# A change to a kernel

A Trainium2 kernel in Tile for eight cores. Each change is traced through the code before it is run; then its result is given, and at the end why.

## The inputs

From the reference program:

~~~python
D_MODEL = 1024
BATCH = 1
SEQ = 512
DEPTH = 1
CHUNK = 64
Q_BLOCK = 128
SB_HEADS = 8
SB_HEAD_DIM = 64
SB_WIDTH = SB_HEADS * SB_HEAD_DIM
RET_HEADS = 4
RET_KEY_DIM = 128
RET_VALUE_DIM = 128
RET_QK_WIDTH = RET_HEADS * RET_KEY_DIM
RET_V_WIDTH = RET_HEADS * RET_VALUE_DIM
D_FF = 4 * D_MODEL
RMS_EPS = 1e-6
GN_EPS = 1e-5
ROPE_BASE = 10000.0
SPLIT_SIZES = (SB_WIDTH, SB_WIDTH, SB_WIDTH,
               RET_QK_WIDTH, RET_QK_WIDTH, RET_V_WIDTH, RET_V_WIDTH,
               D_MODEL, D_MODEL)
SPLIT_POINTS = tuple(int(p) for p in np.cumsum(SPLIT_SIZES)[:-1])
W_IN_COLS = int(sum(SPLIT_SIZES))
kernel_name = "sandwich_macaron_stickbreak_retention_hybrid"
_drawn_inputs = setup_float32
def setup_float32(seed: int = 0) -> dict:
    key = jax.random.key(0)
    ks = jax.random.split(key, 20)
    def dense(k, fan_in, fan_out):
        return jax.random.normal(k, (DEPTH, fan_in, fan_out), jnp.float32) * fan_in ** -0.5
    def gain(k):
        return 1.0 + 0.02 * jax.random.normal(k, (DEPTH, D_MODEL), jnp.float32)
    return {
        "x": jax.random.normal(ks[0], (BATCH, SEQ, D_MODEL), jnp.float32),
        "g_ffn1_pre": gain(ks[1]),
        "g_ffn1_post": gain(ks[2]),
        "w_ffn1_gate": dense(ks[3], D_MODEL, D_FF),
        "w_ffn1_up": dense(ks[4], D_MODEL, D_FF),
        "w_ffn1_down": dense(ks[5], D_FF, D_MODEL),
        "g_mix_pre": gain(ks[6]),
        "w_in": dense(ks[7], D_MODEL, W_IN_COLS),
        "w_proj_sb": dense(ks[8], SB_WIDTH, D_MODEL),
        "w_proj_ret": dense(ks[9], RET_V_WIDTH, D_MODEL),
        "w_out": dense(ks[10], D_MODEL, D_MODEL),
        "g_mix_post": gain(ks[11]),
        "g_ffn2_pre": gain(ks[12]),
        "g_ffn2_post": gain(ks[13]),
        "w_ffn2_gate": dense(ks[14], D_MODEL, D_FF),
        "w_ffn2_up": dense(ks[15], D_MODEL, D_FF),
        "w_ffn2_down": dense(ks[16], D_FF, D_MODEL),
    }
def setup_float32(seed=0):
    import zlib
    import numpy as np
    out = dict(_drawn_inputs(seed))
    spreads = {}
    factors = {'g_ffn1_pre': 2.904,
     'g_ffn1_post': 4.391,
     'g_mix_post': 11.022,
     'g_ffn2_pre': 19.849,
     'g_ffn2_post': 33.831}
    for name, (base, spread) in spreads.items():
        noise = np.random.default_rng([zlib.crc32(name.encode()), seed]).standard_normal(out[name].shape)
        drawn = base * np.exp(spread * noise) if base else spread * noise
        out[name] = __import__('jax').numpy.asarray(drawn.astype(out[name].dtype))
    for name, factor in factors.items():
        out[name] = (out[name] * factor).astype(out[name].dtype)
    return out
def setup_inputs():
    return {k: jnp.asarray(v).astype(jnp.bfloat16) for k, v in setup_float32(0).items()}
~~~

## The kernel

This version passes the check below. Lines that stand in the diff are not repeated here, as marked.

~~~python
from contextlib import ExitStack
import ml_dtypes
import numpy as np
import concourse.bass as bass
from concourse import mybir
BF = mybir.dt.bfloat16
F32 = mybir.dt.float32
AF = mybir.ActivationFunctionType
OP = mybir.AluOpType
M8 = ("core_a", "core_b", "hbm")
GROUPS = [list(range(8))]
# ... lines 12 to 17 stand in the diff
    return {
        "w_ffn1_gate": col, "w_ffn1_up": col, "w_ffn1_down": row,
        "w_ffn2_gate": col, "w_ffn2_up": col, "w_ffn2_down": row,
        "w_proj_sb": col, "w_proj_ret": col, "w_out": row,
    }
def _tables():
    bf = ml_dtypes.bfloat16
    p = np.arange(128)
    ident = np.eye(128)
    rot = np.zeros((128, 128))
    rot[np.arange(64) + 64, np.arange(64)] = -1.0
    rot[np.arange(64), np.arange(64) + 64] = 1.0
    hide = np.where(p[None, :] >= p[:, None], -1e30, 0.0)
    sel = np.zeros((128, 2, 32))
    for q2 in range(2):
        sel[p, q2, q2 * 16 + p % 16] = 1.0
    small = np.concatenate([rot, hide, sel.reshape(128, -1)], 1)
    grp = (p[:, None] % 16 == p[None, :] % 16).astype(np.float32) / 1024.0
    pos = np.arange(512)
    inv = 10000.0 ** (-(np.arange(64) / 64.0))
    ang = inv[:, None] * pos[None, :]
    cos = np.concatenate([np.cos(ang)] * 2, 0)
    sin = np.concatenate([np.sin(ang)] * 2, 0)
    per = np.zeros((8, 128, 256 + NB * 384))
    for core in range(8):
        head, par = core // 2, core % 2
        lg = np.log(1.0 - 2.0 ** (-5.0 - head))
        c = np.arange(64)
        for w in range(4):
            d = (3 - w) * 128 + par * 64 + c[None, :] - p[:, None]
            per[core, :, w * 64:(w + 1) * 64] = np.where(d >= 0, np.exp(np.maximum(d, 0) * lg), 0.0)
        for t in range(NB):
            b = 256 + t * 384
            qp = t * 128 + par * 64 + c
            kp = t * 128 + p
            sc = 128.0 ** -0.5
            per[core, :, b:b + 192] = np.concatenate([cos[:, qp], cos[:, kp] * sc], 1)
            per[core, :, b + 192:b + 384] = np.concatenate([sin[:, qp], sin[:, kp] * sc], 1)
    return ident.astype(bf), small.astype(bf), grp, per.astype(bf)
def kernel(tc, ins, outs):
    nc = tc.nc
    ident_np, small_np, grp_np, per_np = _tables()
    ident_d = nc.inline_tensor(ident_np, name="kident")
    small_d = nc.inline_tensor(small_np, name="ksmall")
    grp_d = nc.inline_tensor(grp_np, name="kgrp")
    per_d = nc.inline_tensor(per_np, name="kper")
    pid = nc.sync.partition_id()
    par64 = (nc.vector.partition_id() % 2) * 64
    hd128 = (pid // 2) * 128
    sb64 = pid * 64
# ... lines 68 to 76 stand in the diff
            if after is not None:
                tc.add_manual_dep(
                    d.ins, after.ins.name,
                    mybir.DependencyInfo(mybir.DependencyClass.Sync, mybir.DependencyReason.DATA),
                    reason="keeps loads out of the exchanges' way")
            return d
        xt = [cst.tile([128, 1024], BF, name=f"xt{t}") for t in range(NB)]
        xrows = ins["x"][0].rearrange("(t p) d -> t p d", p=128)
        load(xt[0][:], xrows[0])
        ident_t = cst.tile([128, 128], BF, name="ident")
# ... lines 87 to 100 stand in the diff
        for t in range(NB):
            nc.gpsimd.memset(left[:, t, (t + 1) * 128:(t + 1) * 128 + 1], 1.0)
        def ffn_weights(i):
            wg = [cst.tile([128, 2, 512], BF, name=f"wg{i}_{c}") for c in range(4)]
            wu = [cst.tile([128, 2, 512], BF, name=f"wu{i}_{c}") for c in range(4)]
            wd = [cst.tile([128, 2, 1024], BF, name=f"wd{i}_{c}", tag=f"wd{c}") for c in range(2)]
            g = ins[f"w_ffn{i}_gate"][0].rearrange("(c k p) f -> c p k f", c=4, p=128)
            u = ins[f"w_ffn{i}_up"][0].rearrange("(c k p) f -> c p k f", c=4, p=128)
            d = ins[f"w_ffn{i}_down"][0].rearrange("(c k p) f -> c p k f", c=2, p=128)
            def gu(c, after=None):
                load(wg[c][:], g[c], after)
                load(wu[c][:], u[c])
            def down(c, after=None):
                load(wd[c][:], d[c], after)
            return (wg, wu, wd), gu, down
        W = {}
        W[1], gu1, down1 = ffn_weights(1)
        W[2], gu2, down2 = ffn_weights(2)
        for c in range(4):
            gu1(c)
        load(xt[2][:], xrows[2])
        for c in range(2):
            down1(c)
        load(xt[3][:], xrows[3])
        win = ins["w_in"][0].rearrange("(k p) f -> p k f", p=128)
        wsb = cst.tile([128, 8, 128], BF, name="wsb")
        wv = cst.tile([128, 8, 192], BF, name="wv")
        wqr = cst.tile([128, 8, 128], BF, name="wqr")
        wkr = cst.tile([128, 8, 128], BF, name="wkr")
        wgr = cst.tile([128, 8, 128], BF, name="wgr")
        wgt = cst.tile([128, 8, 2, 128], BF, name="wgt")
        per = cst.tile([128, per_np.shape[2]], BF, name="per")
        decay = per[:, 0:256].rearrange("p (w c) -> p w c", w=4)
        wps = cst.tile([128, 8, 128], BF, name="wps")
        wpr = cst.tile([128, 4, 128], BF, name="wpr")
        wo = cst.tile([128, 1024], BF, name="wo")
        small = cst.tile([128, small_np.shape[1]], BF, name="small")
        rot, hide = small[:, 0:128], small[:, 128:256]
        sel = small[:, 256:320].rearrange("p (q m) -> p q m", q=2)
        grp = cst.tile([128, 128], F32, name="grp")
        gpost = cst.tile([128, 3, 128], BF, name="gpost")
        xown = cst.tile([128, NB, 128], BF, name="xown")
        xv = ins["x"][0].rearrange("(t S s) (q c) -> S q s t c", t=NB, S=8, q=8)
        def own(*qs):
            for q in qs:
                load(xown[q * 16:(q + 1) * 16], xv[bass.ds(pid, 1), q].squeeze(0))
        load(wsb[:, :, 0:64], win[:, :, bass.ds(sb64, 64)])
        load(small[:], small_d[:, :])
        load(wsb[:, :, 64:128], win[:, :, bass.ds(sb64 + 512, 64)])
        load(grp[:], grp_d[:, :])
        for j, n in enumerate(("g_ffn1_post", "g_mix_post", "g_ffn2_post")):
            load(gpost[:, j, :], ins[n][0].rearrange("(q c) -> q c", q=8).unsqueeze(1).broadcast_to([8, 16, 128]))
        load(wkr[:], win[:, :, bass.ds(hd128 + 2048, 128)])
        own(0, 1, 2)
        load(wqr[:], win[:, :, bass.ds(hd128 + 1536, 128)])
        own(3, 4, 5)
        load(wv[:, :, 0:64], win[:, :, bass.ds(sb64 + 1024, 64)])
        own(6, 7)
        def loads_1(a):
            load(wv[:, :, 64:192], win[:, :, bass.ds(hd128 + 2560, 128)], a)
            load(per[:], per_d[bass.ds(pid, 1)].squeeze(0))
        def loads_2(a):
            load(wgr[:], win[:, :, bass.ds(hd128 + 3072, 128)], a)
        def loads_3(a):
            load(wgt[:, :, 0, :], win[:, :, bass.ds(pid * 128 + 3584, 128)], a)
            load(wgt[:, :, 1, :], win[:, :, bass.ds(pid * 128 + 4608, 128)])
        def loads_4(a):
            ps_v = ins["w_proj_sb"][0].rearrange("(r d) c -> d r c", d=64)
            load(wps[0:64], ps_v, a)
            load(wps[64:128], ps_v)
# ... lines 171 to 188 stand in the diff
        def exchange(src, view=lambda a: a, **kw):
            i = len(used)
            used.append(i)
# ... lines 192 to 517 stand in the diff
~~~

## The check

Each version is built for the chip and then run in the instruction-level simulator with its race detector on. The run must end, and the outputs must be finite and agree with the reference within bounds. A version can fail by a data race, a semaphore race, a deadlock, NaN or inf, wrong values, a read of memory that it has not written, or a refusal by the build. The simulator fills memory that was never written with NaN and refuses most reads of bytes that still belong to an earlier tile. Tile gives a tile its slot at its first write; tiles of one tag take their slots in the order in which the code first writes them, while other ready work may be reordered; a deadlock over slots is found when the kernel is built.

## Change 1, to the kernel above

~~~diff
--- before.py
+++ after.py
@@ -12,6 +12,17 @@
 RMS_EPS = 1e-6
 GN_EPS = 1e-5
 NB = 4
+ORDER = (
+    "nrm.0 nrm.1 pt.0 pt.0 h.0 pt.1 pt.1 h.0 h.0 h.0 h.1 h.0 h.0 h.1 h.0 nrm.2 h.0 h.1 h.1 h.1 nrm.3 "
+    "gains.0 h.1 pt.2 h.1 d.0 h.1 e.0 pt.3 pt.3 d.1 pt.2 e.1 h.2 h.3 h.2 h.2 h.2 h.3 s.0 h.2 h.2 r.0 h.2 "
+    "h.3 s.1 h.2 L1.0 h.3 q.0 h.3 r.1 h.3 h.3 h.3 p.0 d.2 e.2 q.1 L2.0 d.3 e.3 p.1 pq.0 L3.0 L4.0 L5.0 "
+    "L6.0 L7.0 L8.0 L9.0 L10.0 L11.0 s.2 z.0 r.2 pv.0 kq.0 s.3 pq.1 q.2 wt.0 r.3 pp.0 z.1 pr.0 kq.1 pv.1 "
+    "q.3 rs.0 pr.1 wt.1 ga.0 ga.1 gb.1 pp.1 gb.0 p.2 r2.0 p.3 rs.1 r2.1 po.0 po.1 pq.2 pq.3 gb.3 z.2 kq.2 "
+    "z.3 kq.3 pv.3 pr.2 pv.2 pr.3 gb.2 pp.3 pm.1 wt.2 ga.2 pp.2 ga.3 wt.3 pm.0 po2.1 rs.3 rs.2 po2.0 r2.3 "
+    "r2.2 s.1 r.1 po.3 s.0 po.2 r.0 q.1 pm.3 p.1 pm.2 q.0 po2.3 po2.2 p.0 h.1 h.1 h.1 h.1 h.1 h.1 s.2 h.1 "
+    "h.1 r.2 h.0 h.0 h.0 h.0 h.0 q.2 h.0 s.3 h.0 h.0 r.3 p.2 d.1 e.1 d.0 q.3 e.0 h.2 h.2 p.3 h.2 h.2 h.2 "
+    "h.2 h.2 s.0 h.2 h.3 h.3 fin.0 s.1 h.3 h.3 h.3 d.2 e.2 fin.1 h.3 h.3 h.3 d.3 s.2 e.3 fin.2 s.3 fin.3"
+).split()
 def input_shard_spec():
     col = (None, None, M8)
     row = (None, M8, None)
@@ -68,9 +79,9 @@
     with ExitStack() as es:
         cst = es.enter_context(tc.sbuf_pool(name="cst", bufs=1))
         wk = es.enter_context(tc.sbuf_pool(name="wk", bufs=2))
-        psA = es.enter_context(tc.psum_pool(name="psA", bufs=4))
-        psD = es.enter_context(tc.psum_pool(name="psD", bufs=2))
-        psS = es.enter_context(tc.psum_pool(name="psS", bufs=2))
+        ps = es.enter_context(tc.psum_pool(name="ps", bufs=8))
+        def bank(shape, dt=F32):
+            return ps.tile(shape, dt, name="bank", tag="bank")
         es.enter_context(tc.manual_schedule(engines={mybir.EngineType.PE, mybir.EngineType.SP}))
         def load(out, in_, after=None):
             d = nc.sync.dma_start(out=out, in_=in_)
@@ -87,14 +98,14 @@
         load(ident_t[:], ident_d[:, :])
         ident = ident_t[:]
         load(xt[1][:], xrows[1])
-        gr = cst.tile([24, 128], BF, name="gr")
-        for j, n in enumerate(("g_ffn1_pre", "g_mix_pre", "g_ffn2_pre")):
-            nc.scalar.dma_start(out=gr[j * 8:(j + 1) * 8, :], in_=ins[n][0].rearrange("(k p) -> k p", p=128))
         heat = cst.tile([128, 128], BF, name="heat")
         nc.vector.memset(heat[:], 0.0)
         warm = cst.tile([128, 1], F32, name="warm")
         nc.vector.memset(warm[:], 0.0)
         nc.scalar.activation(warm[:], warm[:], AF.Sigmoid)
+        gr = cst.tile([24, 128], BF, name="gr")
+        for j, n in enumerate(("g_ffn1_pre", "g_mix_pre", "g_ffn2_pre")):
+            nc.scalar.dma_start(out=gr[j * 8:(j + 1) * 8, :], in_=ins[n][0].rearrange("(k p) -> k p", p=128))
         nh = cst.tile([128, 1], F32, name="nh")
         nc.gpsimd.memset(nh[:], -0.5)
         left = cst.tile([128, NB, 513], F32, name="left")
@@ -171,18 +182,19 @@
         def loads_5(a):
             load(wpr[:], ins["w_proj_ret"][0].rearrange("(r d) c -> d r c", d=128), a)
             load(wo[:], ins["w_out"][0])
-        dummy = psS.tile([128, 512], F32, name="dummy", tag="S")
+        pe = []
+        def mm(*a, **k):
+            pe[:] = [nc.tensor.matmul(*a, **k)]
+        def tr(*a):
+            pe[:] = [nc.tensor.transpose(*a)]
+        dummy = bank([128, 512])
         for _ in range(34):
-            nc.tensor.matmul(dummy[:, 0:128], lhsT=heat[:], rhs=heat[:], start=True, stop=True)
-        gps = psS.tile([128, 24], BF, name="gps", tag="S")
-        nc.tensor.transpose(gps[:], gr[:], ident[0:24, 0:24])
+            mm(dummy[:, 0:128], lhsT=heat[:], rhs=heat[:], start=True, stop=True)
+        gps = bank([128, 24], BF)
+        tr(gps[:], gr[:], ident[0:24, 0:24])
         gpre = cst.tile([128, 3, 8], F32, name="gpre")
         nc.scalar.copy(gpre[:], gps[:].rearrange("p (j k) -> p j k", j=3))
         gph = cst.tile([128, 3, 128], F32, name="gph")
-        def rstd_of(ms):
-            r = wk.tile([128, 1], F32, name="rstd", tag="rstd", bufs=4)
-            nc.gpsimd.tensor_tensor(r[0:ms.shape[0]], ms, nh[0:ms.shape[0]], OP.pow)
-            return r
         land = [cst.tile([128, 1024], BF, name=f"land{i}") for i in range(7 * NB)]
         cc = es.enter_context(tc.collective(replica_groups=GROUPS, shared_outs=[a[:] for a in land], sems=7 * NB))
         used = []
@@ -192,326 +204,318 @@
             inc = cc.remote_dma_broadcast_einops(view(land[i][:]), src, remote_sem=cc.sems[i], **kw)
             cc.wait_inc(cc.sems[i], inc, acquire=[view(land[i][:])])
             return view(land[i][:])
-        MM = 0.066
-        def first_norm(t, box):
-            ss = wk.tile([128, 2], F32, name="ss2", tag="ss2", bufs=4)
-            junk = wk.tile([128, 1024], BF, name="junk", tag="junk")
-            nc.scalar.activation(junk[:, 0:512], xt[t][:, 0:512], AF.Square, accum_out=ss[:, 0:1])
-            nc.vector.scalar_tensor_tensor(junk[:, 512:], xt[t][:, 512:], 1.0, xt[t][:, 512:], OP.mult, OP.mult,
-                                           accum_out=ss[:, 1:2])
-            ms = wk.tile([128, 1], F32, name="ms", tag="ms", bufs=4)
-            me = wk.tile([128, 1], F32, name="me", tag="me", bufs=4)
-            nc.vector.tensor_scalar(me[:], ss[:, 1:2], 1.0 / 1024, RMS_EPS, OP.mult, OP.add)
-            nc.vector.scalar_tensor_tensor(ms[:], ss[:, 0:1], 1.0 / 1024, me[:], OP.mult, OP.add)
-            r = rstd_of(ms[:])
-            hTs = []
-            for h in range(2):
-                hb = wk.tile([128, 512], BF, name="hb", tag="hb", bufs=4)
-                nc.vector.tensor_scalar(hb[:], xt[t][:, h * 512:(h + 1) * 512], r[:], None, OP.mult)
-                pt = psD.tile([128, 4, 128], BF, name="pt", tag="D")
+        def tmp(name, shape, dt=F32, bufs=2):
+            return wk.tile(shape, dt, name=name, tag=name, bufs=bufs)
+        def rstd_of(ms):
+            r = tmp("rstd", [128, 1], bufs=4)
+            nc.gpsimd.tensor_tensor(r[0:ms.shape[0]], ms, nh[0:ms.shape[0]], OP.pow)
+            return r
+        ksall = cst.tile([64, 512], BF, name="ksall")
+        krall = cst.tile([128, 512], BF, name="krall")
+        vall = cst.tile([128, NB, 192], BF, name="vall")
+        def mean_square(t, split):
+            ss = tmp("ss2", [128, 2], bufs=4)
+            junk = tmp("junk", [128, 1024], BF)
+            ms = tmp("ms", [128, 1], bufs=4)
+            if split:
+                nc.scalar.activation(junk[:, 0:512], xt[t][:, 0:512], AF.Square, accum_out=ss[:, 0:1])
+                nc.vector.scalar_tensor_tensor(junk[:, 512:], xt[t][:, 512:], 1.0, xt[t][:, 512:], OP.mult, OP.mult,
+                                               accum_out=ss[:, 1:2])
+                me = tmp("me", [128, 1], bufs=4)
+                nc.vector.tensor_scalar(me[:], ss[:, 1:2], 1.0 / 1024, RMS_EPS, OP.mult, OP.add)
+                nc.vector.scalar_tensor_tensor(ms[:], ss[:, 0:1], 1.0 / 1024, me[:], OP.mult, OP.add)
+            else:
+                nc.scalar.activation(junk[:], xt[t][:], AF.Square, accum_out=ss[:, 0:1])
+                nc.vector.tensor_scalar(ms[:], ss[:, 0:1], 1.0 / 1024, RMS_EPS, OP.mult, OP.add)
+            return ms
+        class Block:
+            def __init__(self, t):
+                self.t = t
+            def nrm(self):
+                t = self.t
+                r = rstd_of(mean_square(t, t == 0)[:])
+                self.hb = []
+                for h in range(2):
+                    hb = tmp("hb", [128, 512], BF, bufs=4)
+                    nc.vector.tensor_scalar(hb[:], xt[t][:, h * 512:(h + 1) * 512], r[:], None, OP.mult)
+                    self.hb.append(hb)
+                self.hT = []
+            def pt(self):
+                h = len(self.hT)
+                pt = bank([128, 4, 128], BF)
                 for k in range(4):
-                    nc.tensor.transpose(pt[:, k, :], hb[:, k * 128:(k + 1) * 128], ident)
+                    tr(pt[:, k, :], self.hb[h][:, k * 128:(k + 1) * 128], ident)
                 hT = wk.tile([128, 4, 128], BF, name="hT1", tag=f"hT1_{h}", bufs=3)
                 g = gpre[:, 0, 4 * h:4 * h + 4].unsqueeze(2)
                 nc.vector.tensor_tensor(hT[:], pt[:], g.broadcast_to([128, 4, 128]), OP.mult)
-                hTs.append(hT)
-            box.append(lambda k: hTs[k // 4][:, k % 4, :])
-            yield 8 * MM, 1.0
-        def ffn(i, rhs, box, outer_k=False):
-            wg, wu, wd = W[i]
-            act = wk.tile([128, 4, 128], BF, name="act", tag="act")
-            def mm(ps, m, j, k):
-                w = (wg, wu)[j][k // 2]
-                nc.tensor.matmul(ps[:, m % 2, j, :], lhsT=w[:, k % 2, m * 128:(m + 1) * 128], rhs=rhs(k),
-                                 start=(k == 0 and (not outer_k or (m % 2 == 0 and j == 0))), stop=(k == 7),
-                                 skip_group_check=outer_k)
-            def evac(ps, b):
-                sg = wk.tile([128, 2, 128], BF, name="sg", tag="sg")
-                nc.scalar.activation(sg[:], ps[:, :, 0, :], AF.Sigmoid)
-                sw = wk.tile([128, 2, 128], F32, name="sw", tag="sw")
-                nc.vector.tensor_tensor(sw[:], sg[:], ps[:, :, 0, :], OP.mult)
-                nc.vector.tensor_tensor(act[:, 2 * b:2 * b + 2, :], sw[:], ps[:, :, 1, :], OP.mult)
-            def gu_tile():
-                return psA.tile([128, 2, 2, 128], F32, name="gu", tag="A")
-            if outer_k:
-                ps = [gu_tile(), gu_tile()]
-                for c in range(4):
-                    for m in range(4):
+                self.hT.append(hT)
+                self.rhs = lambda k: self.hT[k // 4][:, k % 4, :]
+                self.ffn = 1
+                self.step = 0
+            def mm(self, gu, m, j, k, outer):
+                w = W[self.ffn][j][k // 2]
+                mm(gu[:, m % 2, j, :], lhsT=w[:, k % 2, m * 128:(m + 1) * 128], rhs=self.rhs(k),
+                                 start=(k == 0 and (not outer or (m % 2 == 0 and j == 0))), stop=(k == 7),
+                                 skip_group_check=outer)
+            def evac(self, gu):
+                sg = tmp("sg", [128, 2, 128], BF)
+                nc.scalar.activation(sg[:], gu[:, :, 0, :], AF.Sigmoid)
+                sw = tmp("sw", [128, 2, 128])
+                nc.vector.tensor_tensor(sw[:], sg[:], gu[:, :, 0, :], OP.mult)
+                act = tmp("act", [128, 2, 128], BF, bufs=8)
+                nc.vector.tensor_tensor(act[:], sw[:], gu[:, :, 1, :], OP.mult)
+                self.act.append(act)
+            def h(self):
+                i, self.step = self.step, self.step + 1
+                if i == 0:
+                    self.act, self.gu = [], []
+                if self.ffn == 1 and self.t < 2:
+                    c, b = divmod(i, 2)
+                    if c == 0:
+                        self.gu.append(bank([128, 2, 2, 128]))
+                    for m in (2 * b, 2 * b + 1):
                         for j in range(2):
                             for k in (2 * c, 2 * c + 1):
-                                mm(ps[m // 2], m, j, k)
-                        if c == 3 and m % 2:
-                            evac(ps[m // 2], m // 2)
-                    yield 16 * MM, (1.1 if c == 3 else 1.6 - 16 * MM)
-            else:
-                for b in range(2):
-                    ps1 = gu_tile()
-                    for m in (2 * b, 2 * b + 1):
-                        for j in range(2):
-                            for k in range(8):
-                                mm(ps1, m, j, k)
-                        if m % 2:
-                            evac(ps1, b)
-                        yield 16 * MM, (1.1 if m == 3 else 0)
-            src = wk.tile([128, 1024], BF, name="src", tag="src")
-            for n in range(2):
-                pd = psD.tile([128, 512], F32, name="pd", tag="D")
+                                self.mm(self.gu[b], m, j, k, True)
+                    if c == 3:
+                        self.evac(self.gu[b])
+                else:
+                    m, j = divmod(i, 2)
+                    if i % 4 == 0:
+                        self.gu.append(bank([128, 2, 2, 128]))
+                    for k in range(8):
+                        self.mm(self.gu[-1], m, j, k, False)
+                    if i % 4 == 3:
+                        self.evac(self.gu[-1])
+            def drain(self, n, pd):
+                if n == 0:
+                    self.src = tmp("src", [128, 1024], BF)
+                    nc.scalar.copy(self.src[:, 0:512], pd[:])
+                else:
+                    nc.vector.tensor_copy(self.src[:, 512:], pd[:])
+                    self.rcv = exchange(self.src[:], rearrange="R (S s) f -> S (R s) f")
+            def down(self, n):
+                pd = bank([128, 512])
                 for k in range(4):
-                    nc.tensor.matmul(pd[:], lhsT=act[:, k, :], rhs=wd[k // 2][:, k % 2, n * 512:(n + 1) * 512],
+                    mm(pd[:], lhsT=self.act[k // 2][:, k % 2, :],
+                                     rhs=W[self.ffn][2][k // 2][:, k % 2, n * 512:(n + 1) * 512],
                                      start=(k == 0), stop=(k == 3))
-                drain(src[:, n * 512:(n + 1) * 512], pd, n)
-                if n == 1:
-                    box.append(a2a(src))
-                yield 16 * MM, (3.2 if n else 0)
-        def drain(dst, pd, n):
-            if n == 0:
-                nc.scalar.copy(dst, pd[:])
-            else:
-                nc.vector.tensor_copy(dst, pd[:])
-        def a2a(src):
-            return exchange(src[:], rearrange="R (S s) f -> S (R s) f")
-        def stat(src, pcol, eps):
-            junk = wk.tile([128, 128], BF, name="junk2", tag="junk2")
-            ss = wk.tile([128, 1], F32, name="ss", tag="ss", bufs=4)
-            nc.scalar.activation(junk[:], src, AF.Square, accum_out=ss[:])
-            nc.tensor.matmul(pcol, lhsT=grp[:], rhs=ss[:], start=True, stop=True)
-            ms = wk.tile([128, 1], F32, name="ms", tag="ms", bufs=4)
-            nc.vector.tensor_scalar(ms[:], pcol, eps, None, OP.add)
-            return rstd_of(ms[:])
-        def residual(rcv, j, eps, xprev, odt, box, hook=None):
-            ps = psS.tile([128, 512], F32, name="sum", tag="S")
-            for q2 in range(2):
-                for g in range(4):
-                    q = 2 * g + q2
-                    last = nc.tensor.matmul(ps[32 * g:32 * g + 32, 0:128], lhsT=sel[:, q2, :],
-                                            rhs=rcv[:, q * 128:(q + 1) * 128], start=(q2 == 0), stop=(q2 == 1),
-                                            tile_position=(0, 32 * g))
-            if hook:
-                hook(last)
-            yield 4 * MM, 0.6
-            r = stat(ps[:, 0:128], ps[:, 128:129], eps)
-            t1 = wk.tile([128, 128], F32, name="t1", tag="t1")
-            nc.vector.scalar_tensor_tensor(t1[:], ps[:, 0:128], r[:], gph[:, j, :], OP.mult, OP.mult)
-            xn = wk.tile([128, 128], odt, name="xn", tag=f"xn{j}", bufs=4)
-            nc.vector.tensor_tensor(xn[:], t1[:], xprev, OP.add)
-            box.append(xn)
-            yield MM, 2.0
-        def to_all(xn, j, box, hook=None):
-            ps = psS.tile([128, 512], F32, name="st2", tag="S")
-            r = stat(xn[:], ps[:, 0:1], RMS_EPS)
-            hb = wk.tile([128, 128], BF, name="hb2", tag="hb2")
-            nc.vector.tensor_scalar(hb[:], xn[:], r[:], None, OP.mult)
-            yield MM, 1.1
-            pt = psS.tile([128, 8, 16], BF, name="pt2", tag="S")
-            nc.tensor.transpose(pt[:].rearrange("p k r -> p (k r)"), hb[:], ident)
-            mine = wk.tile([128, 8, 16], BF, name="mine", tag="mine")
-            last = nc.vector.tensor_tensor(mine[:], pt[:], gpre[:, j, :].unsqueeze(2).broadcast_to([128, 8, 16]),
-                                           OP.mult)
-            every = exchange(mine[:], view=lambda a: a.rearrange("p (R k r) -> p R k r", R=8, k=8),
-                             repeat="R p k r -> S p R k r")
-            if hook:
-                hook(last)
-            box.append(every)
-            yield MM, 2.8
-        ksall = cst.tile([64, 512], BF, name="ksall")
-        krall = cst.tile([128, 512], BF, name="krall")
-        vall = cst.tile([128, NB, 192], BF, name="vall")
-        projected = set()
-        def project(t, every, S):
-            rhs = lambda k: every[:, :, k, :]
-            hs = wk.tile([128, 8, 128], BF, name="hs", tag="hs")
-            nc.vector.tensor_copy(hs[:].rearrange("p k (R s) -> p R k s", R=8), every[:])
-            hq = wk.tile([128, 8, 64], BF, name="hq", tag="hq")
-            nc.vector.tensor_copy(hq[:], hs[:, :, bass.ds(par64, 64)])
-            pq = psA.tile([128, 128], F32, name="pq", tag="A")
-            for k in range(8):
-                nc.tensor.matmul(pq[:], lhsT=wsb[:, k, :], rhs=rhs(k), start=(k == 0), stop=(k == 7))
-            S["qs"] = qs = wk.tile([64, 128], BF, name="qs", tag="qs")
-            nc.scalar.mul(qs[:], pq[0:64, :], 0.125)
-            nc.vector.tensor_copy(ksall[:, t * 128:(t + 1) * 128], pq[64:128, :])
-            yield 8 * MM, 0
-            pqk = psA.tile([128, 192], F32, name="pqk", tag="A")
-            for k in range(8):
-                nc.tensor.matmul(pqk[:, 64:192], lhsT=wkr[:, k, :], rhs=rhs(k), start=(k == 0), stop=(k == 7))
-            for k in range(8):
-                nc.tensor.matmul(pqk[:, 0:64], lhsT=wqr[:, k, :], rhs=hq[:, k, :], start=(k == 0), stop=(k == 7))
-            raw = wk.tile([128, 192], BF, name="raw", tag="raw")
-            nc.scalar.copy(raw[:], pqk[:])
-            b = 256 + t * 384
-            c1 = wk.tile([128, 192], F32, name="c1", tag="c1")
-            nc.vector.tensor_tensor(c1[:], pqk[:], per[:, b:b + 192], OP.mult)
-            yield 12 * MM, 0
-            pv = psA.tile([128, 192], F32, name="pv", tag="A")
-            for k in range(8):
-                nc.tensor.matmul(pv[:], lhsT=hs[:, k, :], rhs=wv[:, k, :], start=(k == 0), stop=(k == 7))
-            nc.scalar.copy(vall[:, t, :], pv[:])
-            pp = psA.tile([128, 192], F32, name="pp", tag="A")
-            nc.tensor.matmul(pp[:], lhsT=rot, rhs=raw[:], start=True, stop=True)
-            c2 = wk.tile([128, 192], F32, name="c2", tag="c2")
-            nc.vector.tensor_tensor(c2[:], pp[:], per[:, b + 192:b + 384], OP.mult)
-            S["qr"] = qr = wk.tile([128, 64], BF, name="qr", tag="qr")
-            nc.vector.tensor_tensor(qr[:], c1[:, 0:64], c2[:, 0:64], OP.add)
-            nc.vector.tensor_tensor(krall[:, t * 128:(t + 1) * 128], c1[:, 64:192], c2[:, 64:192], OP.add)
-            projected.add(t)
-            yield 14 * MM, 0
-            pr = psA.tile([64, 128], F32, name="pr", tag="A")
-            for k in range(8):
-                nc.tensor.matmul(pr[:], lhsT=hq[:, k, :], rhs=wgr[:, k, :], start=(k == 0), stop=(k == 7))
-            tg = wk.tile([64, 128], F32, name="tg", tag="tg")
-            nc.scalar.activation(tg[:], pr[:], AF.Sigmoid)
-            S["sg"] = sgr = wk.tile([64, 128], F32, name="sgr", tag="sgr")
-            nc.vector.tensor_tensor(sgr[:], tg[:], pr[:], OP.mult)
-            yield 8 * MM, 0.3
-        def gates(t, every, S):
-            pg = psA.tile([128, 2, 128], F32, name="pg", tag="A")
-            for j in range(2):
+                self.drain(n, pd)
+            def d(self):
+                self.down(0)
+            def e(self):
+                self.down(1)
+            def stat(self, src, pcol):
+                junk = tmp("junk2", [128, 128], BF)
+                ss = tmp("ss", [128, 1], bufs=4)
+                nc.scalar.activation(junk[:], src, AF.Square, accum_out=ss[:])
+                self.ss, self.pcol = ss, pcol
+            def rstd(self):
+                mm(self.pcol, lhsT=grp[:], rhs=self.ss[:], start=True, stop=True)
+                ms = tmp("ms", [128, 1], bufs=4)
+                nc.vector.tensor_scalar(ms[:], self.pcol, RMS_EPS, None, OP.add)
+                return rstd_of(ms[:])
+            def s(self):
+                self.sum = bank([128, 512])
+                for q2 in range(2):
+                    for g in range(4):
+                        q = 2 * g + q2
+                        mm(self.sum[32 * g:32 * g + 32, 0:128], lhsT=sel[:, q2, :],
+                                         rhs=self.rcv[:, q * 128:(q + 1) * 128], start=(q2 == 0), stop=(q2 == 1),
+                                         tile_position=(0, 32 * g))
+                self.stat(self.sum[:, 0:128], self.sum[:, 128:129])
+            def residual(self, j, odt):
+                r = self.rstd()
+                t1 = tmp("t1", [128, 128])
+                nc.vector.scalar_tensor_tensor(t1[:], self.sum[:, 0:128], r[:], gph[:, j, :], OP.mult, OP.mult)
+                xn = tmp(f"xn{self.t}", [128, 128], odt)
+                nc.vector.tensor_tensor(xn[:], t1[:], xown[:, self.t, :] if j == 0 else self.x[:], OP.add)
+                self.x = xn
+            def r(self):
+                self.residual(self.stage, F32)
+                self.st = bank([128, 1])
+                self.stat(self.x[:], self.st[:])
+            def q(self):
+                r = self.rstd()
+                self.hx = tmp("hb2", [128, 128], BF)
+                nc.vector.tensor_scalar(self.hx[:], self.x[:], r[:], None, OP.mult)
+            def p(self):
+                pt = bank([128, 8, 16], BF)
+                tr(pt[:].rearrange("p k r -> p (k r)"), self.hx[:], ident)
+                mine = tmp("mine", [128, 8, 16], BF)
+                g = gpre[:, self.stage + 1, :].unsqueeze(2)
+                nc.vector.tensor_tensor(mine[:], pt[:], g.broadcast_to([128, 8, 16]), OP.mult)
+                self.every = exchange(mine[:], view=lambda a: a.rearrange("p (R k r) -> p R k r", R=8, k=8),
+                                      repeat="R p k r -> S p R k r")
+                every = self.every
+                self.rhs = lambda k: every[:, :, k, :]
+                self.stage += 1
+                self.ffn = 2
+                self.step = 0
+            def fin(self):
+                self.residual(2, BF)
+                t = self.t
+                xall = exchange(self.x[:], view=lambda a: a.rearrange("p (q c) -> p q c", q=8),
+                                repeat="R (q s) c -> S (R s) q c", sizes={"s": 16})
+                nc.sync.dma_start(out=outs[0][0, t * 128:(t + 1) * 128, :], in_=xall.rearrange("p q c -> p (q c)"))
+            def pq(self):
+                t = self.t
+                self.hs = tmp("hs", [128, 8, 128], BF)
+                nc.vector.tensor_copy(self.hs[:].rearrange("p k (R s) -> p R k s", R=8), self.every)
+                self.hq = tmp("hq", [128, 8, 64], BF)
+                nc.vector.tensor_copy(self.hq[:], self.hs[:, :, bass.ds(par64, 64)])
+                pq = bank([128, 128])
                 for k in range(8):
-                    nc.tensor.matmul(pg[:, j, :], lhsT=wgt[:, k, j, :], rhs=every[:, :, k, :],
-                                     start=(k == 0), stop=(k == 7))
-            S["gate"] = gate = wk.tile([128, 2, 128], F32, name="gate", tag="gate", bufs=3)
-            nc.scalar.activation(gate[:], pg[:], AF.Sigmoid)
-            yield 16 * MM, 0.4
-        def attend(t, every, S):
-            n = (t + 1) * 128
-            z = psA.tile([128, 512], F32, name="z", tag="A")
-            nc.tensor.matmul(z[:, 0:n], lhsT=S["qs"][:], rhs=ksall[:, 0:n], start=True, stop=False,
-                             skip_group_check=True)
-            nc.tensor.matmul(z[:, n - 128:n], lhsT=ident, rhs=hide, start=False, stop=True, skip_group_check=True)
-            keep = wk.tile([128, 512], F32, name="keep", tag="keep")
-            nc.scalar.activation(keep[:, 0:n], z[:, 0:n], AF.Sigmoid, scale=-1.0)
-            take = wk.tile([128, 512], BF, name="take", tag="take")
-            nc.scalar.activation(take[:, 0:n], z[:, 0:n], AF.Sigmoid)
-            lf = left[:, t, :]
-            nc.vector.tensor_tensor_scan(lf[:, 0:n][:, ::-1], keep[:, 0:n][:, ::-1], keep[:, 0:n][:, ::-1],
-                                         1.0, OP.mult, OP.bypass)
-            w = wk.tile([128, 512], BF, name="w", tag="w")
-            nc.vector.tensor_tensor(w[:, 0:n], take[:, 0:n], lf[:, 1:n + 1], OP.mult)
-            prs = psA.tile([128, t + 1, 64], F32, name="prs", tag="A")
-            for i in range(t + 1):
-                nc.tensor.matmul(prs[:, i, :], lhsT=krall[:, i * 128:(i + 1) * 128], rhs=S["qr"][:],
-                                 start=True, stop=True)
-            sd = wk.tile([128, t + 1, 64], BF, name="sd", tag="sd")
-            nc.vector.tensor_tensor(sd[:], prs[:], decay[:, 3 - t:4, :], OP.mult)
-            yield (1.5 * t + 2.5) * MM, 0
-            yield from gates(t, every, S)
-            pr2 = psD.tile([64, 128], F32, name="pr2", tag="D")
-            for i in range(t + 1):
-                nc.tensor.matmul(pr2[:], lhsT=sd[:, i, :], rhs=vall[:, i, 64:192], start=(i == 0), stop=(i == t))
-            st = wk.tile([64, 6], F32, name="bn", tag="bn")
-            nc.vector.bn_stats(st[:], pr2[:])
-            mv = wk.tile([64, 2], F32, name="mv", tag="mv")
-            nc.vector.bn_aggr(mv[:], st[:])
-            ve = wk.tile([64, 1], F32, name="ve", tag="ve")
-            nc.vector.tensor_scalar(ve[:], mv[:, 1:2], GN_EPS, None, OP.add)
-            r = rstd_of(ve[:])
-            on = wk.tile([64, 128], F32, name="on", tag="on")
-            nc.vector.tensor_scalar(on[:], pr2[:], mv[:, 0:1], r[0:64], OP.subtract, OP.mult)
-            orow = wk.tile([64, 128], BF, name="orow", tag="orow")
-            nc.vector.tensor_tensor(orow[:], on[:], S["sg"][:], OP.mult)
-            yield (t + 1) * MM, 1.0 + 0.6 * t
-            wt = psS.tile([128, 4, 128], BF, name="wt", tag="S")
-            for i in range(t + 1):
-                nc.tensor.transpose(wt[:, i, :], w[:, i * 128:(i + 1) * 128], ident)
-            wT = wk.tile([128, 4, 128], BF, name="wT", tag="wT")
-            nc.scalar.copy(wT[:, 0:t + 1, :], wt[:, 0:t + 1, :])
-            yield (t + 1) * MM, 0.6
-            om = wk.tile([128, 128], BF, name="om", tag="om")
-            po = psD.tile([128, 64], F32, name="po", tag="D")
-            for i in range(t + 1):
+                    mm(pq[:], lhsT=wsb[:, k, :], rhs=self.rhs(k), start=(k == 0), stop=(k == 7))
+                self.qs = tmp("qs", [64, 128], BF, bufs=4)
+                nc.scalar.mul(self.qs[:], pq[0:64, :], 0.125)
+                nc.vector.tensor_copy(ksall[:, t * 128:(t + 1) * 128], pq[64:128, :])
+            def kq(self):
+                pqk = bank([128, 192])
+                for k in range(8):
+                    mm(pqk[:, 64:192], lhsT=wkr[:, k, :], rhs=self.rhs(k), start=(k == 0), stop=(k == 7))
+                for k in range(8):
+                    mm(pqk[:, 0:64], lhsT=wqr[:, k, :], rhs=self.hq[:, k, :], start=(k == 0),
+                                     stop=(k == 7))
+                self.raw = tmp("raw", [128, 192], BF)
+                nc.scalar.copy(self.raw[:], pqk[:])
+                b = 256 + self.t * 384
+                self.c1 = tmp("c1", [128, 192])
+                nc.vector.tensor_tensor(self.c1[:], pqk[:], per[:, b:b + 192], OP.mult)
+            def pv(self):
+                pv = bank([128, 192])
+                for k in range(8):
+                    mm(pv[:], lhsT=self.hs[:, k, :], rhs=wv[:, k, :], start=(k == 0), stop=(k == 7))
+                nc.scalar.copy(vall[:, self.t, :], pv[:])
+            def pp(self):
+                t = self.t
+                pp = bank([128, 192])
+                mm(pp[:], lhsT=rot, rhs=self.raw[:], start=True, stop=True)
+                c2 = tmp("c2", [128, 192])
+                b = 256 + t * 384
+                nc.vector.tensor_tensor(c2[:], pp[:], per[:, b + 192:b + 384], OP.mult)
+                self.qr = tmp("qr", [128, 64], BF, bufs=4)
+                nc.vector.tensor_tensor(self.qr[:], self.c1[:, 0:64], c2[:, 0:64], OP.add)
+                nc.vector.tensor_tensor(krall[:, t * 128:(t + 1) * 128], self.c1[:, 64:192], c2[:, 64:192], OP.add)
+            def pr(self):
+                pr = bank([64, 128])
+                for k in range(8):
+                    mm(pr[:], lhsT=self.hq[:, k, :], rhs=wgr[:, k, :], start=(k == 0), stop=(k == 7))
+                tg = tmp("tg", [64, 128])
+                nc.scalar.activation(tg[:], pr[:], AF.Sigmoid)
+                self.sg = tmp("sgr", [64, 128], bufs=4)
+                nc.vector.tensor_tensor(self.sg[:], tg[:], pr[:], OP.mult)
+            def gate(self, j):
+                pg = bank([128, 128])
+                for k in range(8):
+                    mm(pg[:], lhsT=wgt[:, k, j, :], rhs=self.every[:, :, k, :], start=(k == 0),
+                                     stop=(k == 7))
+                gate = tmp(f"gate{j}", [128, 128], bufs=4)
+                nc.scalar.activation(gate[:], pg[:], AF.Sigmoid)
+                return gate
+            def ga(self):
+                self.g0 = self.gate(0)
+            def gb(self):
+                self.g1 = self.gate(1)
+            def z(self):
+                t = self.t
+                n = (t + 1) * 128
+                z = bank([128, 512])
+                mm(z[:, 0:n], lhsT=self.qs[:], rhs=ksall[:, 0:n], start=True, stop=False,
+                                 skip_group_check=True)
+                mm(z[:, n - 128:n], lhsT=ident, rhs=hide, start=False, stop=True, skip_group_check=True)
+                keep = tmp("keep", [128, 512])
+                nc.scalar.activation(keep[:, 0:n], z[:, 0:n], AF.Sigmoid, scale=-1.0)
+                take = tmp("take", [128, 512], BF)
+                nc.scalar.activation(take[:, 0:n], z[:, 0:n], AF.Sigmoid)
+                lf = left[:, t, :]
+                nc.vector.tensor_tensor_scan(lf[:, 0:n][:, ::-1], keep[:, 0:n][:, ::-1], keep[:, 0:n][:, ::-1],
+                                             1.0, OP.mult, OP.bypass)
+                self.w = tmp("w", [128, 512], BF)
+                nc.vector.tensor_tensor(self.w[:, 0:n], take[:, 0:n], lf[:, 1:n + 1], OP.mult)
+            def wt(self):
+                t = self.t
+                wt = bank([128, 4, 128], BF)
+                for i in range(t + 1):
+                    tr(wt[:, i, :], self.w[:, i * 128:(i + 1) * 128], ident)
+                self.wT = tmp("wT", [128, 4, 128], BF)
+                nc.scalar.copy(self.wT[:, 0:t + 1, :], wt[:, 0:t + 1, :])
+            def rs(self):
+                t = self.t
+                prs = bank([128, t + 1, 64])
+                for i in range(t + 1):
+                    mm(prs[:, i, :], lhsT=krall[:, i * 128:(i + 1) * 128], rhs=self.qr[:],
+                                     start=True, stop=True)
+                self.sd = tmp("sd", [128, 4, 64], BF)
+                nc.vector.tensor_tensor(self.sd[:, 0:t + 1], prs[:], decay[:, 3 - t:4, :], OP.mult)
+            def r2(self):
+                t = self.t
+                pr2 = bank([64, 128])
+                for i in range(t + 1):
+                    mm(pr2[:], lhsT=self.sd[:, i, :], rhs=vall[:, i, 64:192], start=(i == 0), stop=(i == t))
+                st = tmp("bn", [64, 6])
+                nc.vector.bn_stats(st[:], pr2[:])
+                mv = tmp("mv", [64, 2])
+                nc.vector.bn_aggr(mv[:], st[:])
+                ve = tmp("ve", [64, 1])
+                nc.vector.tensor_scalar(ve[:], mv[:, 1:2], GN_EPS, None, OP.add)
+                r = rstd_of(ve[:])
+                on = tmp("on", [64, 128])
+                nc.vector.tensor_scalar(on[:], pr2[:], mv[:, 0:1], r[0:64], OP.subtract, OP.mult)
+                self.orow = tmp("orow", [64, 128], BF)
+                nc.vector.tensor_tensor(self.orow[:], on[:], self.sg[:], OP.mult)
+            def po(self):
+                t = self.t
+                om = tmp("om", [128, 128], BF)
+                po = bank([128, 64])
+                for i in range(t + 1):
+                    for u in range(2):
+                        mm(po[u * 64:(u + 1) * 64, :], lhsT=vall[:, i, 0:64],
+                                         rhs=self.wT[:, i, u * 64:(u + 1) * 64], start=(i == 0), stop=(i == t),
+                                         tile_position=(0, u * 64))
+                nc.scalar.copy(om[:, 0:64], po[:])
+                pt = bank([128, 64], BF)
+                tr(pt[:], self.orow[:], ident[0:64, 0:64])
+                nc.vector.tensor_copy(om[:, 64:128], pt[:])
+                self.oall = exchange(om[:], view=lambda a: a.rearrange("p (R f) -> p R f", R=8),
+                                     repeat="R p f -> S p R f")
+            def pm(self):
+                oall = self.oall
+                pm = [bank([128, 64]) for _ in range(2)]
+                for r in range(8):
+                    for u in range(2):
+                        mm(pm[u][:], lhsT=wps[u * 64:(u + 1) * 64, r, :],
+                                         rhs=oall[u * 64:(u + 1) * 64, r, 0:64], start=(r == 0), stop=(r == 7),
+                                         tile_position=(u * 64, 0))
+                pr = bank([128, 128])
+                for d in range(4):
+                    mm(pr[:], lhsT=wpr[:, d, :], rhs=oall[:, 2 * d:2 * d + 2, 64:128],
+                                     start=(d == 0), stop=(d == 3))
+                mg = tmp("mg", [128, 2, 128])
                 for u in range(2):
-                    nc.tensor.matmul(po[u * 64:(u + 1) * 64, :], lhsT=vall[:, i, 0:64],
-                                     rhs=wT[:, i, u * 64:(u + 1) * 64], start=(i == 0), stop=(i == t),
-                                     tile_position=(0, u * 64))
-            nc.scalar.copy(om[:, 0:64], po[:])
-            pt = psS.tile([128, 64], BF, name="pto", tag="S")
-            nc.tensor.transpose(pt[:], orow[:], ident[0:64, 0:64])
-            nc.vector.tensor_copy(om[:, 64:128], pt[:])
-            S["oall"] = exchange(om[:], view=lambda a: a.rearrange("p (R f) -> p R f", R=8),
-                                 repeat="R p f -> S p R f")
-            yield (t + 2) * MM, 3.0
-        def merge(S, box):
-            oall = S["oall"]
-            pm = [psA.tile([128, 256], F32, name="pm", tag="A") for _ in range(2)]
-            for r in range(8):
-                for u in range(2):
-                    nc.tensor.matmul(pm[u][:, 0:64], lhsT=wps[u * 64:(u + 1) * 64, r, :],
-                                     rhs=oall[u * 64:(u + 1) * 64, r, 0:64], start=(r == 0), stop=(r == 7),
-                                     tile_position=(u * 64, 0))
-            pr = psA.tile([128, 128], F32, name="pmr", tag="A")
-            for d in range(4):
-                nc.tensor.matmul(pr[:], lhsT=wpr[:, d, :], rhs=oall[:, 2 * d:2 * d + 2, 64:128],
-                                 start=(d == 0), stop=(d == 3))
-            mg = wk.tile([128, 2, 128], F32, name="mg", tag="mg")
-            gate = S["gate"]
-            for u in range(2):
-                nc.vector.tensor_tensor(mg[:, 0, u * 64:(u + 1) * 64], gate[:, 0, u * 64:(u + 1) * 64],
-                                        pm[u][:, 0:64], OP.mult)
-            nc.vector.tensor_tensor(mg[:, 1, :], gate[:, 1, :], pr[:], OP.mult)
-            m = wk.tile([128, 128], BF, name="m", tag="m")
-            nc.vector.tensor_tensor(m[:], mg[:, 0, :], mg[:, 1, :], OP.add)
-            yield 8 * MM, 1.0
-            src = wk.tile([128, 1024], BF, name="src", tag="src")
-            for n in range(2):
-                pd = psD.tile([128, 512], F32, name="pd", tag="D")
-                nc.tensor.matmul(pd[:], lhsT=m[:], rhs=wo[:, n * 512:(n + 1) * 512], start=True, stop=True)
-                drain(src[:, n * 512:(n + 1) * 512], pd, n)
-            box.append(a2a(src))
-            yield 8 * MM, 3.2
-        def finish(t, x3):
-            xall = exchange(x3[:], view=lambda a: a.rearrange("p (q c) -> p q c", q=8),
-                            repeat="R (q s) c -> S (R s) q c", sizes={"s": 16})
-            nc.sync.dma_start(out=outs[0][0, t * 128:(t + 1) * 128, :], in_=xall.rearrange("p q c -> p (q c)"))
-        def gu_at(c):
-            return lambda a: gu2(c, a)
-        def down_at(c):
-            return lambda a: down2(c, a)
-        hooks = {(0, 0): loads_1, (0, 1): loads_2, (1, 0): loads_3, (1, 1): loads_4, (2, 0): loads_5,
-                 (2, 1): gu_at(0), (3, 0): gu_at(1), (3, 1): gu_at(2), (0, 2): gu_at(3), (1, 2): down_at(0),
-                 (0, 3): down_at(1)}
-        stage = [0] * NB
-        tiny = [False] * NB
-        def block(t):
-            b, r, x, e, S = [], [], [], [], {}
-            yield from first_norm(t, b)
-            yield from ffn(1, b[0], r, outer_k=(t < 2))
-            stage[t] = 1
-            tiny[t] = True
-            yield from residual(r[0], 0, RMS_EPS, xown[:, t, :], F32, x, hooks.get((t, 0)))
-            yield from to_all(x[0], 1, e, hooks.get((t, 1)))
-            tiny[t] = False
-            yield from project(t, e[0], S)
-            while t and (t - 1) not in projected:
-                yield 0, 0.3
-            yield from attend(t, e[0], S)
-            stage[t] = 2
-            yield from merge(S, r)
-            stage[t] = 3
-            tiny[t] = True
-            yield from residual(r[1], 1, RMS_EPS, x[0][:], F32, x, hooks.get((t, 2)))
-            yield from to_all(x[1], 2, e, hooks.get((t, 3)))
-            tiny[t] = False
-            yield from ffn(2, lambda k: e[1][:, :, k, :], r)
-            tiny[t] = True
-            yield from residual(r[2], 2, RMS_EPS, x[1][:], BF, x)
-            finish(t, x[2])
-        gens = [block(t) for t in range(NB)]
-        ready = [0.0, 0.5, 9.0, 9.0]
-        now = 0.0
-        scaled = False
-        live = set(range(NB))
-        while live:
-            can = [t for t in live if ready[t] <= now + 0.05]
-            if can:
-                t = min(can, key=lambda t: (not tiny[t], stage[t], t))
-            else:
-                t = min(live, key=lambda t: (ready[t], t))
-            got = next(gens[t], None)
-            if got is None:
-                live.remove(t)
-                continue
-            if not scaled:
-                scaled = True
+                    nc.vector.tensor_tensor(mg[:, 0, u * 64:(u + 1) * 64], self.g0[:, u * 64:(u + 1) * 64],
+                                            pm[u][:], OP.mult)
+                nc.vector.tensor_tensor(mg[:, 1, :], self.g1[:], pr[:], OP.mult)
+                self.m = tmp("m", [128, 128], BF)
+                nc.vector.tensor_tensor(self.m[:], mg[:, 0, :], mg[:, 1, :], OP.add)
+            def po2(self):
+                for n in range(2):
+                    pd = bank([128, 512])
+                    mm(pd[:], lhsT=self.m[:], rhs=wo[:, n * 512:(n + 1) * 512], start=True, stop=True)
+                    self.drain(n, pd)
+            stage = 0
+        loads = {
+            "L1": loads_1, "L2": loads_2, "L3": loads_3, "L4": loads_4, "L5": loads_5,
+            "L6": lambda a: gu2(0, a), "L7": lambda a: gu2(1, a), "L8": lambda a: gu2(2, a),
+            "L9": lambda a: gu2(3, a), "L10": lambda a: down2(0, a), "L11": lambda a: down2(1, a),
+        }
+        blocks = [Block(t) for t in range(NB)]
+        for item in ORDER:
+            name, t = item.split(".")
+            if name in loads:
+                loads[name](pe[-1])
+            elif name == "gains":
                 for j, f in ((0, 0.5), (1, 1.0), (2, 0.5)):
                     nc.gpsimd.tensor_scalar(gph[:, j, :], gpost[:, j, :], f, None, OP.mult)
-            now = max(now, ready[t]) + got[0]
-            ready[t] = now + got[1]
+            else:
+                getattr(blocks[int(t)], name)()
~~~

### Trace

1. The hunks, in order.
- `ORDER`: a fixed list of about 190 items that replaces the timed chooser.
- Pools: `psA`/`psD`/`psS` (4+2+2 slots) become `ps` with `bufs=8`, one tag `bank`.
- `gr` and its three ACT loads move below the warm Sigmoid.
- `pe`, `mm` and `tr` wrap the PE instructions; `dummy` and `gps` use `bank`.
- The generators become `class Block`, with tiles from `tmp(name, shape, dt, bufs)`. Altered slots: `act` `[128,2,128]`×8; `xn{t}`×2; `qs`, `qr`, `sgr`×4; `gate0`/`gate1`×4.
- The tail: a `loads` table keyed `L1`..`L11`, `gains`, and a dispatch by `getattr`.

2. Names. Does `mm(gu[:, m % 2, j, :], ...)` inside method `mm` call itself? A bare name in a method skips the class scope, so it finds the kernel's `mm`. Locals such as `pt = bank(...)` are local. No attribute replaces a method: `self.st`, `self.sum`, `self.x`, `self.m`, `self.w` and `self.act` have no method of that name. Closed.

3. Item counts. `h.0` in FFN 1 occurs 1+3+2+1+1 = 8 times, all before `d.0`; `h.1` 1+1+3+1+1+1 = 8, before `d.1`; `h.2` 1+3+2+1+1 = 8; `h.3` 1+1+1+1+1+3 = 8. In FFN 2 `h.1` is 6+2, `h.0` 5+1+2, `h.2` 2+3+2+1, `h.3` 2+3+3. Each is 8 again. The second `p` sets `self.ffn = 2` and `self.step = 0`. Exchanges per block are e, p, po, po2, p, e, fin: 7, so 28 in all, equal to `7 * NB`.

4. Accumulation. For `t < 2`, `c, b = divmod(i, 2)`: i=0 and i=1 open two banks, and i=6 and i=7 evacuate them. `start` is set only at k=0, even m, j=0; the other columns find clear bits and overwrite, as the Trainium skill's PSUM page states. For the other path, i=0 and i=4 open a bank, each (m, j) chain of 8 ends before the next starts, and i=3 and i=7 evacuate. The two row tiles in `pm` have a bank each. Closed.

5. Bank slots. Could eight held banks block PE order? Long holds are `gu` and `sum` (s to r or fin); `st` is first written, and last read, in q. Take the second round: `s.1 r.1 po.3 s.0 po.2 r.0 q.1 pm.3 p.1 pm.2 q.0`. With s.1 as allocation 0, in order of first write, `po.3` is 1-2, `s.0` 3, `po.2` 4-5, `q.1` 6, `pm.3` 7-9, `p.1` 10, `pm.2` 11-13, `q.0` 14. `r.1` last uses 0 before allocation 8; `r.0` last uses 3 before allocation 11. Even strict rotation works. First trip: `gu` of block 0 is 5 and 8 (dummy is 1), last used before allocation 11. Closed.

6. Two-slot tags. `hq`: pq.0, pq.1, then kq.0, pr.0, kq.1, pr.1, all before pq.2. `sd`: rs.3, rs.2, then r2.3, r2.2. `w`: z.2, z.3, then wt.2, wt.3. `orow` and `wT` are read in po.0 and po.1 before r2.3 and wt.2. `hT1_1` goes to blocks 0, 1, 3, 2; the fourth finds block 0 finished. `ss`, four slots: never more than three await PE. Closed.

7. Loads. `wd0`/`wd1` share one slot between W[1] and W[2]. `L10` and `L11` come after `d.3 e.3`, the last W[1] readers. `per` comes in L1, before kq.0; `wgr` in L2, before pr.0; `wgt` in L3, before ga.0; `wps`, `wpr` and `wo` in L4/L5, before pm.1. `gains` precedes `r.0`. Each `after` is `pe[-1]`, an earlier PE instruction. Closed.

8. SBUF space. The altered slots grow: act 2048→4096, gates 3072→4096, sgr 1024→2048, qs 512→1024, qr 256→512, xn 5120→4096. Net +3840 bytes per partition. Is there room?

`cst` in bytes: land 28×2048 = 57344; xt 8192; ident, gr, heat 768; left 8208; wg and wu of both FFNs 32768; shared wd 8192; wsb 2048, wv 3072, wqr/wkr/wgr 6144, wgt 4096; per 3584, wps 2048, wpr 1024, wo 2048; small 640, grp 512, gpost 768, xown 1024; gpre 96, gph 1536, ksall 1024, krall 1024, vall 1536; nh and warm 64. Total 147760.

`wk` in bytes: junk 4096, hb 4096, hT1 6144, sg 1024, sw 2048, act 4096, src 4096 (25600); junk2 512, t1 1024, xn 4096, hb2 512, mine 512 (32256); hs 4096, hq 2048, qs 1024, raw 768, c1 1536, c2 1536, qr 512 (43776); tg 1024, sgr 2048, gates 4096 (50944); keep 4096, take 2048, w 2048, wT 2048 (61184); sd 1024, om 512, orow 512, on 1024, mg 2048, m 512 (66816); columns in 32-byte slots 832. Total 67648.

9. The sum is 215408 bytes. The Trainium skill's SBUF page gives 224 KiB active and about 208 KiB usable after the 16 KiB descriptor scratch: 212992 bytes. The total is 2416 over. The version before is 215408 − 3840 = 211568, which fits by 1424, so the passing build agrees with that limit. All pools share one `ExitStack`, so `cst` and `wk` are live together, and every counted tile is written. The margin is small and the page says "about"; if the scratch were not reserved the total would fit by 13968.

10. Remaining places. `bank` shapes stay within 2 KiB: `[128,2,2,128]` F32 and `[128,512]` F32 are exactly one bank. The third `xn{t}` is bf16 in a slot sized for F32; its predecessor is last read in the stage 1 residual. `gr` is still loaded before its transpose. Nothing further arises.

11. Weighing. Order, slots and accumulation hold. The one fault is space: deeper `act`, `gate`, `sgr`, `qs` and `qr` buffers push the per-partition total past the usable SBUF. That would meet the build before anything runs. The forecast is a refusal for lack of space, with doubt over the exact limit.

Verdict before the run: the build refuses it (chance of passing: 42 in 100).

### Result

The version was refused by the build.

~~~text
ValueError: Not enough space for pool "wk" with 66.0625 kb per partition, max_allocated=0 in MemoryType.SB. There was 63.53125 kb per partition left
Pool allocated at kernel.py:96
~~~

## Trying a fix

Steps 8 and 9 found this fault. Their 67648 bytes for `wk` are the message's 66.0625 kb; 63.53125 kb, or 65056 bytes, were left, so 2592 must go. Returning `act`, `sgr`, `qs` and `qr` to their former bytes frees 3840, and each wave's readers precede the next wave in `ORDER`.

~~~diff
--- before.py
+++ after.py
@@ -263,5 +263,5 @@
                 sw = tmp("sw", [128, 2, 128])
                 nc.vector.tensor_tensor(sw[:], sg[:], gu[:, :, 0, :], OP.mult)
-                act = tmp("act", [128, 2, 128], BF, bufs=8)
+                act = tmp("act", [128, 2, 128], BF, bufs=4)
                 nc.vector.tensor_tensor(act[:], sw[:], gu[:, :, 1, :], OP.mult)
                 self.act.append(act)
@@ -368,5 +368,5 @@
                 for k in range(8):
                     mm(pq[:], lhsT=wsb[:, k, :], rhs=self.rhs(k), start=(k == 0), stop=(k == 7))
-                self.qs = tmp("qs", [64, 128], BF, bufs=4)
+                self.qs = tmp("qs", [64, 128], BF)
                 nc.scalar.mul(self.qs[:], pq[0:64, :], 0.125)
                 nc.vector.tensor_copy(ksall[:, t * 128:(t + 1) * 128], pq[64:128, :])
@@ -395,5 +395,5 @@
                 b = 256 + t * 384
                 nc.vector.tensor_tensor(c2[:], pp[:], per[:, b + 192:b + 384], OP.mult)
-                self.qr = tmp("qr", [128, 64], BF, bufs=4)
+                self.qr = tmp("qr", [128, 64], BF)
                 nc.vector.tensor_tensor(self.qr[:], self.c1[:, 0:64], c2[:, 0:64], OP.add)
                 nc.vector.tensor_tensor(krall[:, t * 128:(t + 1) * 128], self.c1[:, 64:192], c2[:, 64:192], OP.add)
@@ -404,5 +404,5 @@
                 tg = tmp("tg", [64, 128])
                 nc.scalar.activation(tg[:], pr[:], AF.Sigmoid)
-                self.sg = tmp("sgr", [64, 128], bufs=4)
+                self.sg = tmp("sgr", [64, 128])
                 nc.vector.tensor_tensor(self.sg[:], tg[:], pr[:], OP.mult)
             def gate(self, j):
~~~

`wk` falls to 63808 bytes, 1248 under the space left and equal to the former total. At most four `act` tiles are live, all read before the next four. For `sgr`, `qs` and `qr`, blocks 0 and 1 are read by `r2`, `z` and `rs` before `pr.2`, `pq.2` and `pp.3`. The new counts should close no cycle. The remaining risk is a second fault in the new order that the refusal hid. Chance of passing: 80 in 100.

The patched version passed the check.

The run confirms that the four new `bufs` counts fit, and the check found no second fault; the patched version was not run on a chip. It cures the fault, giving up the added depth of `act`, `sgr`, `qs` and `qr`. By count `act` and `sgr` alone free 3072, enough without the other two; no hunk was tested alone. Another place is the gates, whose former three slots would free 1024, which is not enough alone.

## Why change 1 failed

The rule is that pools entered on one `ExitStack` are held at once, so `cst` and `wk` must fit together in the usable bytes of a partition. It comes from the size of SBUF less the descriptor scratch, as the Trainium skill's SBUF page gives it. Before the change the shallower buffers of `wk` protected these lines: it took 63808 bytes and fitted with 1248 to spare.

The build refuses this version, so no program exists and nothing reaches a chip.

The trace in hindsight. The forecast was right, by the right cause. Steps 8 and 9 decided it, and the count for `wk` is exact.

False in step 9: "2416 over" is 2592, and "fits by 1424" is 1248. As `wk` is exact, the gap of 176 lies in the 147760 of step 8 or in the assumed limit of 212992. The rounding of `left` from 8208 to 8224 explains 16 of it; the printed lines do not explain the other 160. The "215408", the "211568" and the "fits by 13968" of step 9 carry at least the error of 16.

False in step 6: "pq.0, pq.1, then kq.0"; `ORDER` has `kq.0` before `pq.1`, and two slots still suffice. False in step 1: "about 190 items"; there are 200.

The doubt whether the scratch is reserved is settled: the space left agrees with a limit near 208 KiB. The patched version passed, which bears out the conclusions of steps 5 and 6 on order and slots.

To carry over. When a change deepens `bufs` or splits tags in a pool nearly full, add up every tag of the SBUF pools held together in bytes, with slots rounded to 32, against about 208 KiB per partition.
